# A change to a kernel

A Trainium2 kernel in raw Bass. Each change is traced through the code before it is run; then its result is given, and at the end why.

## The inputs

From the reference program:

~~~python
D_MODEL = 1024
BATCH = 1
SEQ = 256
DEPTH = 2
N_META = 16
D_RNN = D_MODEL
LRU_HEADS = 16
LRU_HEAD_DIM = D_RNN // LRU_HEADS
CONV_A = 4
LRU_C = 8.0
D_CONV = D_MODEL
CONV_B = 3
N_GROUPS = 4
EXPERTS_PER_GROUP = 8
N_EXPERTS = N_GROUPS * EXPERTS_PER_GROUP
TOP_K = 2
D_EXPERT = D_MODEL // 2
BLK = 128
N_MIXERS = 2
N_A_LAYERS = (DEPTH + 1) // 2
N_B_LAYERS = DEPTH // 2
ALPHA = (2.0 * DEPTH) ** 0.25
BETA = (8.0 * DEPTH) ** -0.25
LN_EPS = 1e-5
SSM_GROUP = 16
N_GROUPS_2 = D_MODEL // SSM_GROUP
SSM_STATE = 64
DT_MIN = 1e-3
DT_MAX = 1e-1
N_HEADS = 8
QK_NOPE = 128
QK_ROPE = 64
V_HEAD = 128
Q_LORA = 384
KV_LORA = 256
ROPE_THETA = 10000.0
Q_BLOCK = 128
SM_SCALE = (QK_NOPE + QK_ROPE) ** -0.5
NEG_INF = -1e30
D_FF = 4 * D_MODEL
N_A_LAYERS_2 = DEPTH // 2
N_B_LAYERS_2 = DEPTH - N_A_LAYERS_2
DN_ALPHA = (2 * DEPTH) ** 0.25
DN_BETA = (8 * DEPTH) ** -0.25
RMS_EPS = 1e-6
_drawn_inputs = setup_inputs
def setup_inputs(seed=0):
    out = dict(first_inputs(seed))
    for name, value in second_inputs(seed + 1).items():
        if name != "x":
            out[name + "_2"] = value
    return out
def setup_inputs(seed=0):
    import zlib
    import numpy as np
    out = dict(_drawn_inputs(seed))
    spreads = {}
    factors = {'lru_conv_b': 3.752,
     'lru_b_a': 8.0,
     'lru_b_i': 8.0,
     'moe_b_group': 8.0,
     'moe_b_expert': 7.02,
     'ssm_lam_re_2': 64.0,
     'ssm_lam_im_2': 45.768,
     'ssm_log_dt_2': 46.848,
     'ssm_b_re_2': 63.936,
     'ssm_b_im_2': 64.0,
     'ssm_c_re_2': 64.0,
     'ssm_c_im_2': 64.0,
     'kv_norm_g_2': 8.0,
     'q_norm_g_2': 8.0}
    for name, (base, spread) in spreads.items():
        noise = np.random.default_rng([zlib.crc32(name.encode()), seed]).standard_normal(out[name].shape)
        drawn = base * np.exp(spread * noise) if base else spread * noise
        out[name] = __import__('jax').numpy.asarray(drawn.astype(out[name].dtype))
    for name, factor in factors.items():
        out[name] = (out[name] * factor).astype(out[name].dtype)
    return out
~~~

## The kernel

This version passes the check below. Parts that the changes do not touch are left out, as marked.

~~~python
from contextlib import ExitStack
import math
import numpy as np
import concourse.bass as bass
from concourse import mybir
F32 = mybir.dt.float32
I32 = mybir.dt.int32
U32 = mybir.dt.uint32
ALU = mybir.AluOpType
ACT = mybir.ActivationFunctionType
AX = mybir.AxisListType
P = 128
D = 1024
DC = D // P
NMETA = 16
SEQ = 256
T = NMETA + SEQ
BLOCKS = [(0, NMETA), (NMETA, P), (NMETA + P, P)]
ALPHA = 4.0 ** 0.25
LN_EPS = 1e-5
RMS_EPS = 1e-6
NG, EPG = 4, 8
NE = NG * EPG
DE = D // 2
CAP = 32
ROUND_ROWS = NE * CAP
MAX_ROUNDS = -(-T // CAP)
SLOT = 4096
# ... lines 29 to 35 stand in the diff
TURNS_AT = {10: (0, 1), 11: (2, 3), 12: (4,), 13: (5,), 14: (6,), 15: (7,), 16: (8,), 17: (9,), 18: (10,), 19: (11,),
            20: (12, 13), 21: (14,), 22: (15, 16), 23: (17, 18), 24: (19, 20), 25: (21, 22)}
LH, LHD = 16, 64
SC_BANKS = ((4, 5, 2), (3, 6, 7))
CONV_A, CONV_B = 4, 3
SG, SC, SS = 64, 16, 64
STATE_BANKS = (0, 1, 7)
ST = SG * SS // P
HEADS, NOPE, ROPE, VH = 8, 128, 64, 128
QL, KVL = 384, 256
SM_SCALE = (NOPE + ROPE) ** -0.5
DFF = 4 * D
NPAIR = DFF // P // 2
BIG = 1.0e30
ROUNDER = 1.5 * 2.0 ** 23
TWO_PI = 2.0 * math.pi
PI2_A = 6.28125
PI2_B = float(np.float32(np.round((TWO_PI - PI2_A) * 2.0 ** 21) / 2.0 ** 21))
PI2_C = TWO_PI - PI2_A - PI2_B
PI_IN = 3.1415925
def first_and_second_block(nc, a, out):
    tab_dram = nc.dram_tensor("s5_tables", [3, P, SLOT], F32).ap()
    ctx = ExitStack()
    with ctx:
        def sb(name, shape, dt=F32):
            return ctx.enter_context(nc.sbuf_tensor(name, shape, dt))
        moe_blocks = [[0, 1, 2], [1, 2]]
        ln_blocks = {"mix0": [0, 1, 2], "ffn0": [1, 2], "mix1": [1, 2], "ffn1": [1, 2],
                     "s5": [1, 2], "mlp0": [1, 2], "mla": [1, 2], "mlp1": [1, 2]}
        ln_order = list(ln_blocks)
        shared, base = {}, {}
        def share(kind, counts):
            total = 0
            for name, n in counts:
                shared[name], base[name] = kind, total
                total += n
        for kind in ("var", "sd", "normed"):
            share(kind, [(f"{n}_{kind}", len(b)) for n, b in ln_blocks.items()])
        for kind in ("turned", "hT"):
            share(kind, [(f"x_{kind}", 6)] + [(f"{n}_{kind}", 2 * len(b)) for n, b in ln_blocks.items()])
        share("mixed", [(f"{n}_mixed", len(b)) for n, b in ln_blocks.items() if n[:3] not in ("ffn", "mlp")])
# ... lines 77 to 79 left out
        for kind in ("gate_up", "silu", "hid_ready", "hid_turned", "hidT_ready", "down", "y_ready", "weights_in_slots",
                     "combined"):
# ... lines 82 to 87 left out
        for kind in ("logits", "choice", "ranks", "totals", "glog", "gexp", "vdiff", "vexp", "choices_ready",
                     "choices_turned", "choices_flat", "choices_spread", "spread_out", "rounds_known"):
            share(kind, [(f"{kind}{l}", 1) for l in range(2)])
        share("masked", [(f"masked{l}", 3 - l) for l in range(2)])
        for kind in ("ff_pair", "ff_copied", "ff_sq"):
# ... lines 93 to 103 left out
        share("left_ready", [("lru_z", 8), ("sc_z", 8), ("s5_y", 8), ("glu_done", 8), ("oT", 8)])
# ... lines 105 to 108 left out
        share("projected_2", [("lru_gated", 8), ("sc_v", 8), ("s5_bu", DC), ("scores", 2 * HEADS)])
        share("projected_3", [("sc_bg", 8), ("s5_summed", DC), ("weighed", HEADS)])
        sems = {}
        def S(name):
            name = shared.get(name, name)
            if name not in sems:
                sems[name] = nc.alloc_semaphore(name)
            return sems[name]
        def nth(name, count):
            return S(name), base.get(name, 0) + count
        ring = sb("ring", [P, NSLOT, SLOT])
        work = sb("work", [P, 16384])
# ... lines 121 to 127 left out
        before = sb("before", [P, P])
# ... lines 129 to 148 left out
        ps = ctx.enter_context(nc.psum_tensor("ps", [P, 8, 512], F32))
# ... lines 150 to 215 left out
        expert_slots, expert_turn, expert_free, expert_order = {}, {}, {}, {}
        def place_experts(l):
            six = [(at + j) % NSLOT for j in range(6)]
            sets = []
            for b in range(2):
                s = six[3 * b:3 * b + 3]
                down_first = s[0] + 1 != s[1]
                expert_order[l, b] = ("down", "gate", "up") if down_first else ("gate", "up", "down")
                sets.append({k: s[j] for j, k in enumerate(expert_order[l, b])})
            for e in range(NE):
                for kind in ("gate", "up", "down"):
                    if e == EXTRA:
                        expert_slots[l, e, kind] = None
                        continue
                    turned = e if e < EXTRA else e - 1
# ... lines 231 to 250 left out
        def region(start, *shape):
            n = 1
            for x in shape:
                n *= x
            v = work[:, start:start + n]
            if len(shape) == 2:
                return v.rearrange("p (a b) -> p a b", a=shape[0])
            if len(shape) == 3:
                return v.rearrange("p (a b c) -> p a b c", a=shape[0], b=shape[1])
            return v
# ... lines 261 to 321 left out
        same_ch = work[:, 3348 + 64 * 14 + 8:3348 + 64 * 14 + 40]
        shifted = pre_row(0, 3 * P).rearrange("p (k n) -> p k n", k=3)
        skip_d = pre_row(15, ST)
        prod = [pre_row(16 + i, SG) for i in range(4)]
        spread_ch = pre_row(16, P)
        fold, skip_in = pre_row(18, SG), pre_row(19, ST)
        w_tmp = pre_row(16, ST * SC).rearrange("p (s c) -> p s c", c=SC)
        tab_b = region(4884, ST, 2, SS)
        raw_b = work[0:SG, 4884:4884 + 3 * 1024].rearrange("g (i p c) -> g i p c", i=3, c=SC)
        c_lines = region(4884, ST, 2 * SC)
        d_tmp = region(5908, ST, 4 * SC)
        x_tmp = region(7956, SG, SC)
        x_all = region(8980, SG, 4, SC)
        x_flat = work[:, 8980:13076]
        tab_w = region(8980, ST, 2, 4 * SC)
        tab_t = region(13124, ST, 4 * SC)
        b_turned = [region(13124 + 1024 * i, SC, SG) for i in range(2)]
        s5_c = region(15172, 2, DC, SS)
        c_states = [region(15172 + 512 * i, ST, SC) for i in range(2)]
        s5_cos = region(4096, ST, NCH)
        s5_sines = region(6144, 2, ST, NCH)
        s5_decay = region(10240, ST, NCH)
        rot_k, rot_t = region(12288, ST, NCH), region(14336, ST, NCH)
        iota_c = region(3648, NCH)
        s5_u = region(12288, ST, NCH)
        s5_yr = region(14336, ST, NCH)
        s5_p1 = [region(512 * b, 2, 4, NCH) for b in range(2)]
        s5_p2 = [region(1024 + 512 * b, 2, 4, NCH) for b in range(2)]
        s5_v = [region(2048 + 512 * b, 2, 4, NCH) for b in range(2)]
        pick_ch = region(3584, 4, P)
        fold_ch = region(3136, 32)
        pick_back = region(3200, 4, 32)
        s5_h = [t.rearrange("p (i t c) -> p i t c", i=2, t=4) for t in (multi[:, 2048:2560], multi[:, 2560:3072])]
        s5_q1 = [rowb[:, 512 * b:512 * b + 512].rearrange("p (i t c) -> p i t c", i=2, t=4) for b in range(2)]
        s5_q2 = [tmp_a[:, 512 * b:512 * b + 512].rearrange("p (i t c) -> p i t c", i=2, t=4) for b in range(2)]
        s5_g = region(4096, DC, SEQ)
        s5_y = region(12288, DC, SEQ)
        s5_sig = [region(10240 + 256 * b, SEQ) for b in range(2)]
        ff = region(0, DFF // P, SEQ)
        qnT = region(0, HEADS, SEQ)
# ... lines 362 to 368 stand in the diff
        ckvT = region(10880, KVL // P, SEQ)
        cqT = region(11392, QL // P, SEQ)
        cos_t = region(12160, 2, ROPE // 2)
        sin_t = region(12224, 2, ROPE // 2)
        ang = region(12288, 2, ROPE // 2)
        angk = region(12352, 2, ROPE // 2)
        qr_in = region(12416, HEADS, ROPE)
        qr_rot = region(12928, HEADS, ROPE)
        prob = [region(13568 + 256 * b, SEQ) for b in range(2)] + [region(12416 + 256 * b, SEQ) for b in range(2)]
        probT = [region(14080 + 256 * b, 2, P) for b in range(2)]
        sq_sum = region(14592, 64)
        rope_u = region(14656, 512)
        pos_i = sb("pos_i", [P, 2], I32)
        pos_f = sb("pos_f", [P, 2])
        inv_f = region(15168, ROPE // 2)
        g_kv = region(15200, KVL)
        g_q = region(15456, QL)
        qr_rot_b = [qr_rot, qr_in]
        kr2 = region(15840, 2, 2, ROPE)
        block = ctx.enter_context(nc.Block())
        ln_rows = {
            "mix0": (a["ln_g"][0, 0:1], a["ln_b"][0, 0:1]), "ffn0": (a["ln_g"][0, 1:2], a["ln_b"][0, 1:2]),
            "mix1": (a["ln_g"][1, 0:1], a["ln_b"][1, 0:1]), "ffn1": (a["ln_g"][1, 1:2], a["ln_b"][1, 1:2]),
            "s5": (a["ln_mix_g_2"][0:1], a["ln_mix_b_2"][0:1]), "mlp0": (a["ln_ffn_g_2"][0:1], a["ln_ffn_b_2"][0:1]),
            "mla": (a["ln_mix_g_2"][1:2], a["ln_mix_b_2"][1:2]), "mlp1": (a["ln_ffn_g_2"][1:2], a["ln_ffn_b_2"][1:2]),
        }
        def packed(ap):
            return ap.rearrange("t (p k) -> t k p", k=DC)
        def unpacked(ap):
            return ap.rearrange("t (k p) -> t p k", k=DC)
        def two(ap, k):
            return ap.rearrange("t (a b) -> t a b", b=k)
        @block.sync
        def _(sp):
            def slot_free(when):
                if when:
                    sp.wait_ge(*nth(when[0], when[1]))
            def load_experts(l, name):
                w = {"gate": a["moe_w_gate"][l], "up": a["moe_w_up"][l], "down": a["moe_w_down"][l]}
                def load(e, kind):
                    s = expert_slots[l, e, kind]
                    src = w[kind][e]
                    if kind == "down":
                        src = src.rearrange("(g p r) n -> p g (r n)", p=P, r=2)
                    else:
                        src = src.rearrange("(p k) n -> p (k n)", k=DC)
                    if s is not None:
                        dst = ring[:, s, :]
                        slot_free(expert_free[l, e, kind])
                        done = loaded[s]
                    elif kind == "down":
                        dst, done = extra_down[l], S("extra_down")
                    else:
                        dst, done = extra_gu[l][:, SLOT * (kind == "up"):SLOT * (kind == "up") + SLOT], S(f"extra_gu{l}")
                    if kind == "down":
                        dst = dst.rearrange("p (g n) -> p g n", g=2)
                    sp.dma_start(dst, src).then_inc(done, 16)
                for kind in expert_order[l, 0]:
                    load(0, kind)
                if l == 0:
                    sp.wait_ge(*nth("lru_z", DC))
                else:
                    sp.wait_ge(*nth("tabs_stored", 48))
                for kind in ("gate", "up"):
                    load(EXTRA, kind)
                for kind in expert_order[l, 1]:
                    load(1, kind)
# ... lines 436 to 444 stand in the diff
                    sp.wait_ge(*nth(f"down{l}", NE))
                    with sp.Fori(1, rounds) as r:
                        with sp.Fori(0, NE) as e:
                            n = (r - 1) * NE + e
                            sp.wait_ge(*nth(f"more_slots{l}", n + 1))
                            for kind, s in (("gate", 0), ("up", 1), ("down", 2)):
                                src = w[kind][e]
                                if kind == "down":
                                    src = src.rearrange("(g p r) n -> p g (r n)", p=P, r=2)
                                    dst = ring[:, s, :].rearrange("p (g n) -> p g n", g=2)
                                else:
                                    src = src.rearrange("(p k) n -> p (k n)", k=DC)
                                    dst = ring[:, s, :]
                                sp.dma_start(dst, src).then_inc(S(f"more_loaded{l}"), 16)
                        sp.wait_ge(*nth(f"more_used{l}", r * NE))
                        sp.sem_inc(S("more_rounds"), 1)
                sp.end_ifs()
            for b, (t0, n) in enumerate(BLOCKS):
                src = a["meta_tokens"] if b == 0 else a["x"][0, t0 - NMETA:t0 - NMETA + n, :]
                sp.dma_start(hres[0:n, b, :], src).then_inc(S(f"x_loaded{b}"), 16)
            for h, signal in enumerate((S("lru_x0_first"), loaded[place["lru_x0"]])):
                sp.dma_start(ring[:, place["lru_x0"], 2048 * h:2048 * h + 2048].rearrange("p (k n) -> p k n", k=4),
                             plan[0][1][:, 4 * h:4 * h + 4, :]).then_inc(signal, 16)
            vec = [(a["lru_conv_w"][0], 4), (a["lru_conv_b"], 1), (a["lru_b_a"], 1), (a["lru_b_i"], 1),
                   (a["lru_lambda"], 1), (a["sc_conv_w"][0], 3), (a["ssm_d_2"], 1),
                   (a["ln_g"][0, 1:2], 1), (a["ln_b"][0, 1:2], 1)]
            r = 0
            for src, n in vec:
                sp.dma_start(rowb[r:r + n, :], src).then_inc(S("vectors_loaded"), 16)
                r += n
            for i, w in enumerate((a["lru_w_a"][0], a["lru_w_i"][0])):
                for j in range(2):
                    sp.dma_start(w_gates[64 * j:64 * j + 64, i],
                                   w.rearrange("(m j) d e -> j d m e", j=2)[j]).then_inc(S("gates_loaded"), 16)
            names = [entry[0] for entry in plan]
            for name, src, _ in plan[1:]:
                if name in ("experts0", "experts1"):
                    load_experts(int(name[-1]), name)
                    continue
                s = place[name]
# ... lines 485 to 498 left out
        def _(pool):
# ... lines 500 to 545 left out
            pool.wait_ge(*nth("down0", EXTRA + 1))
# ... lines 547 to 552 left out
            pool.wait_ge(*nth("down1", EXTRA + 1))
# ... lines 554 to 587 left out
        def _(pe):
# ... lines 589 to 676 left out
            def combine(l, w, y, wm, first):
                for b in (1, 2):
                    t0 = BLOCKS[b][0] - (0 if l == 0 else NMETA)
                    for q in range(4):
                        r = slice(32 * q, 32 * q + 32)
# ... lines 682 to 887 left out
            def lru_gates(m):
# ... lines 889 to 891 left out
                for i in range(2):
                    for j in range(2):
                        h = slice(64 * j, 64 * j + 64)
# ... lines 895 to 985 left out
            halves = (slice(0, 64), slice(64, 128))
            def s5_inputs(i):
                pe.wait_ge(*nth("ffn1_hT", 2 * i + 2))
                for k in range(CHUNK):
                    for q in range(4):
                        r = slice(32 * q, 32 * q + 32)
# ... lines 992 to 1156 left out
            wkv = slot_view("kv_b", 2, HEADS * (NOPE + VH)).rearrange("p k (h n) -> p k h n", h=HEADS)
            for h in range(HEADS):
# ... lines 1159 to 1177 left out
                    mm.then_inc(S("values"), 1)
            for b in range(2):
                bank = (7, 0)[b]
                pe.wait_ge(*nth("values_out", b + 1))
                for hh in range(2):
                    slot_wait(pe, f"q_b{hh}")
                    w = slot_view(f"q_b{hh}", 3, 768).rearrange("p k (h n) -> p k h n", h=4)
                    for k in range(3):
                        mm = pe.matmul(ps[:, bank, 256 * hh:256 * hh + 256].rearrange("p (h n) -> p h n", h=4),
                                       cqT[:, k, P * b:P * b + P], w[:, k, :, NOPE:NOPE + ROPE],
                                       start=(k == 0), stop=(k == 2), skip_group_check=True)
                mm.then_inc(S("q_rope"), 1)
            def rope_turned():
                for b in range(2):
                    pe.wait_ge(*nth("q_rotated", b + 1))
                    pe.wait_ge(*nth("values_out", 4))
                    for g in range(4):
                        mm = pe.transpose(ps[:, (1, 6)[b], P * g:P * g + P], qr_rot_b[b].rearrange("p h n -> p (h n)")[:, P * g:P * g + P],
                                          ident[:, :])
                    mm.then_inc(S("qr_turned"), 1)
                pe.wait_ge(*nth("k_rotated", 2))
                pe.wait_ge(*nth("q_rotated", 1))
                for b in range(2):
                    mm = pe.transpose(ps[:, 7, P * b:P * b + P], kr2[:, b].rearrange("p a n -> p (a n)"), ident[:, :])
                mm.then_inc(S("kr_turned"), 1)
            for h in range(HEADS):
                name = f"q_b{h // 4}"
                if h == HEADS - 2:
                    rope_turned()
                w = slot_view(name, 3, 768).rearrange("p k (h n) -> p k h n", h=4)
                if h % 2 == 0:
                    pe.wait_ge(*nth("keys_out", h // 2 + 1))
                for k in range(3):
                    mm = pe.matmul(ps[:, 2 + h // 2, SEQ * (h % 2):SEQ * (h % 2) + SEQ], w[:, k, h % 4, 0:NOPE], cqT[:, k, :],
                                   start=(k == 0), stop=(k == 2), skip_group_check=True)
                if h % 2:
                    mm.then_inc(S("queries"), 1)
            pe.wait_ge(*nth("attn_left", 1))
            def scores(u):
                h, b = u // 2, u % 2
# ... lines 1218 to 1226 stand in the diff
                pe.wait_ge(*nth("prob_normed", u + 1))
                if u >= 2:
                    pe.wait_ge(*nth("probT", u - 1))
                for c in range(b + 1):
                    mm = pe.transpose(ps[:, 4 + b, P * c:P * c + P], prob[u % 4][:, P * c:P * c + P], ident[:, :])
                mm.then_inc(S("prob_turned"), 1)
            def weigh(u):
                h, b = u // 2, u % 2
                pe.wait_ge(*nth("probT", u + 1))
                if h >= 2 and b == 0:
                    pe.wait_ge(*nth("oT", h - 1))
                for c in range(b + 1):
                    mm = pe.matmul(ps[:, 6 + h % 2, P * b:P * b + P], val[:, c, VH * h:VH * h + VH], probT[b][:, c, :],
                                   start=(c == 0), stop=(c == b), skip_group_check=True)
                if b == 1:
                    mm.then_inc(S("weighed"), 1)
            for u in range(2 * HEADS + 4):
                if u < 2 * HEADS:
                    scores(u)
                if 3 <= u < 2 * HEADS + 3:
                    turn(u - 3)
                if u >= 4:
                    weigh(u - 4)
            rows_out("mla", [1, 2], ["attn_out0", "attn_out1"], oT, NMETA, "oT")
            mlp(1, "mla")
        @block.scalar
        def _(act):
            A = nc.scalar.activation
            step = [0]
            def link(ins):
                step[0] += 1
                ins.then_inc(S("act_step"), 1)
                act.wait_ge(*nth("act_step", step[0]))
            def evac_turned(n, blocks, bank=0, only=None):
                for i, b in enumerate(blocks):
                    if only is not None and i != only:
                        continue
                    t0, m = BLOCKS[b]
                    for h in range(2):
                        j = 2 * i + h
                        act.wait_ge(*nth(f"{n}_turned", j + 1))
                        if n == "ffn1":
                            A(hT[:, 4 * h:4 * h + 4, NMETA:T].rearrange("p m (k c) -> p m k c", k=CHUNK)[:, :, :, 32 * i:32 * i + 32],
                              ps[:, bank + j % 2, :].rearrange("p (m c k) -> p m k c", m=4, k=CHUNK), ACT.Copy).then_inc(S(f"{n}_hT"), 1)
                            continue
                        A(hT[:, 4 * h:4 * h + 4, t0:t0 + m], ps[:, bank + j % 2, :].rearrange("p (c n) -> p c n", c=4)[:, :, 0:m],
                          ACT.Copy).then_inc(S(f"{n}_hT"), 1)
# ... lines 1274 to 1280 left out
            def s5_constants(e):
# ... lines 1282 to 1292 left out
                for n in TURNS_AT.get(e, ()):
                    if 1 <= n <= 4:
                        act.wait_ge(*nth("prep_turned", n + 1))
                        A(b_turned[(n - 1) // 2][:, 8 * ((n - 1) % 2):8 * ((n - 1) % 2) + 8, :],
                          ps[:, 6, :].rearrange("p (c g) -> p c g", c=8), ACT.Copy).then_inc(S("prep_out"), 1)
                    if 7 <= n <= 8:
                        act.wait_ge(*nth("prep_turned", n + 1))
                        A(c_states[n - 7], ps[:, 6, :].rearrange("p (s c) -> p s c", c=SC), ACT.Copy, scale=(1.0, -1.0)[n - 7])\
                            .then_inc(S("prep_out"), 1)
                    if 12 <= n <= 14:
                        act.wait_ge(*nth("prep_turned", n + 1))
                        A(tab_t[:, :, SC * (14 - n):SC * (15 - n)], ps[:, 6, :].rearrange("p (s c) -> p s c", s=ST), ACT.Copy)\
                            .then_inc(S("prep_out"), 1)
                    if n >= 15:
# ... lines 1307 to 1309 left out
                        A(tab_b[:, 4 * (n - 15):4 * (n - 15) + 4], ps[:, 6, :].rearrange("p (s i n) -> p s i n", s=4, i=2), ACT.Copy)\
# ... lines 1311 to 1321 left out
            def s5_inputs_out(i):
                u_of = s5_u.rearrange("p (m q) c -> p q m c", q=4)
                act.wait_ge(*nth("s5_spread", i + 1))
                A(u_of[:, 0:2, :, 32 * i:32 * i + 32], ps[:, 4 * i:4 * i + 2, 0:SEQ].rearrange("p q (m c) -> p q m c", m=DC), ACT.Copy)\
                    .then_inc(S("s5_u_act"), 1)
            def moe(l):
# ... lines 1328 to 1330 left out
                if l == 0:
                    act.wait_ge(*nth("meta_quads", 1))
                    for hf in range(2):
                        A(meta_quads[:, 512 * hf:512 * hf + 512], ps[:, 2 + hf, :], ACT.Copy).then_inc(S("quads_out"), 1)
# ... lines 1335 to 1345 left out
                def rows_kept(n, bank):
                    act.wait_ge(*nth(f"rows_picked{l}", n + 1))
                    A(picked_rows[n % 2], ps[:, bank, :], ACT.Copy).then_inc(S(f"rows_out{l}"), 1)
                for h in range(2):
                    rows_kept(h, 6 - h)
                for h in range(2):
                    act.wait_ge(*nth(f"dispatched{l}", h + 1))
                    A(xT[0][:, 4 * h:4 * h + 4, :], ps[:, 6 - h, :].rearrange("p (k s) -> p k s", k=4), ACT.Copy)\
                        .then_inc(S(f"xT_ready{l}"), 1)
                for e in range(NE):
# ... lines 1356 to 1358 left out
                    if e == 0:
                        act.wait_ge(*nth(f"choices_turned{l}", 1))
                        A(flat[:, 0:nt], ps[0:4, 5, 0:nt], ACT.Copy).then_inc(S(f"choices_flat{l}"), 1)
                    act.wait_ge(*nth(f"hid_turned{l}", e + 1))
                    A(hidT[b], ps[:, 4 + b, 256:256 + P], ACT.Copy).then_inc(S(f"hidT_ready{l}"), 1)
                    if e == 0:
                        act.wait_ge(*nth(f"choices_spread{l}", 1))
                        A(spread[:, :, 0:nt], ps[:, 0:4, 0:nt], ACT.Copy).then_inc(S(f"spread_out{l}"), 1)
                    if j >= 2 and g + 1 < NGRP:
# ... lines 1368 to 1370 left out
                        A(xT[(g + 1) % 2][:, 4 * h:4 * h + 4, :], ps[:, 6, :].rearrange("p (k s) -> p k s", k=4), ACT.Copy)\
                            .then_inc(S(f"xT_ready{l}"), 1)
                    if l == 0 and e == 0:
                        act.wait_ge(*nth("meta_turned", 1))
                        A(meta_h[:, :, :], ps[:, 6, 0:DC * NMETA].rearrange("p (c t) -> p c t", c=DC), ACT.Copy).then_inc(S("meta_out"), 1)
# ... lines 1376 to 1380 left out
                with act.If(rounds > 1):
                    with act.Fori(1, rounds) as r:
                        with act.Fori(0, NE) as e:
                            n = (r - 1) * NE + e
                            act.wait_ge(*nth(f"more_dispatched{l}", n + 1))
                            A(xT[0][:, :, 0:CAP], ps[:, 6, 0:DC * CAP].rearrange("p (k s) -> p k s", k=DC), ACT.Copy)\
# ... lines 1387 to 1390 left out
                            A(hidT[0], ps[:, 4, 256:256 + P], ACT.Copy).then_inc(S(f"more_hidT{l}"), 1)
# ... lines 1392 to 1412 left out
            for j in range(DC):
                act.wait_ge(*nth("lru_proj", j + 1))
                A(lru_x[:, j, PAD_A:PAD_A + T], ps[:, 2 + j % 4, 0:T], ACT.Copy).then_inc(S("lru_evac"), 1)
# ... lines 1416 to 1419 left out
            for j in range(DC, 2 * DC):
                act.wait_ge(*nth("lru_proj", j + 1))
                A(lru_y[:, j - DC, :], ps[:, 2 + j % 4, 0:T], ACT.Copy if j < DC + 4 else ACT.Gelu_apprx_tanh)\
# ... lines 1423 to 1432 left out
            for m in range(DC):
# ... lines 1434 to 1436 left out
                A(sc_cg[m % 2], ps[:, SC_BANKS[m % 2][0], 0:TC], ACT.Copy).then_inc(S("sc_cg_out"), 1)
            moe(1)
            for g in range(DC + 1):
                if g < DC:
                    act.wait_ge(*nth("s5_summed", g + 1))
                    A(s5_yr[:, 4 * g:4 * g + 4, :], ps[:, 2 + g % 3, 0:SEQ].rearrange("p (t c) -> p t c", t=4), ACT.Copy).then_inc(S("s5_y"), 1)
# ... lines 1443 to 1453 left out
            def mlp(layer, before_):
                for i in range(2):
                    deviations(before_, only=i)
                    evac_turned(before_, [1, 2], only=i)
                for j in range(NPAIR):
                    act.wait_ge(*nth(f"ff_pair{layer}", j + 1))
                    if j >= 4:
                        act.wait_ge(*nth(f"ff_sq{layer}", j - 3))
                    A(ff_p1[j % 4], pair_part(j, 1), ACT.Copy).then_inc(S(f"ff_copied{layer}"), 1)
            mlp(0, "s5")
            for i in range(2):
                deviations("mlp0", only=i)
                evac_turned("mlp0", [1, 2], only=i)
            act.wait_ge(*nth("angles", 1))
            A(sin_t, ang, ACT.Sin).then_inc(S("a_tab"), 1)
            A(angk, ang, ACT.Abs).then_inc(S("a_tab"), 1)
            act.wait_ge(*nth("a_tab", 2))
            A(cos_t, angk, ACT.Sin, scale=-1.0, bias=eps_t[:, 1:2]).then_inc(S("a_tab"), 1)
            for b in range(2):
                for i, (bank, n, full, dst) in enumerate(((2, KVL, KVL + ROPE, ckv), (4, QL, QL, cq))):
                    act.wait_ge(*nth("latent", 2 * b + i + 1))
                    A(dst[:, b, :], ps[:, bank + b, 0:full], ACT.Copy).then_inc(S("latent_out"), 1)
                    A(val[:, 0, 0:n], ps[:, bank + b, 0:n], ACT.Square, accum_out=sq_sum[:, 2 * i + b:2 * i + b + 1])\
                        .then_inc(S("latent_sq"), 1)
                    act.wait_ge(*nth("latent_sq", 2 * b + i + 1))
                    if b == 1:
                        A(sq_sum[:, 4 + 2 * i:6 + 2 * i], sq_sum[:, 2 * i:2 * i + 2], ACT.Sqrt, scale=1.0 / n, bias=eps_t[:, 2:3])\
                            .then_inc(S("latent_rms"), 1)
            act.wait_ge(*nth("ckv_turned", 1))
            A(ckvT, ps[:, 0, :].rearrange("p (k n) -> p k n", k=2), ACT.Copy).then_inc(S("ckvT"), 1)
            for j in range(4):
                act.wait_ge(*nth("keys", j + 1))
                A(knT[:, 2 * j:2 * j + 2, :], ps[:, 2 + j, :].rearrange("p (h n) -> p h n", h=2), ACT.Copy).then_inc(S("keys_out"), 1)
            act.wait_ge(*nth("cq_turned", 1))
            A(cqT[:, 0:2, :], ps[:, 1, :].rearrange("p (k n) -> p k n", k=2), ACT.Copy).then_inc(S("cqT_a"), 1)
            A(cqT[:, 2, :], ps[:, 6, 0:256], ACT.Copy).then_inc(S("cqT_a"), 1)
            act.wait_ge(*nth("cqT_a", 2))
            act.sem_inc(S("cqT"), 1)
            def qr_evac():
                for b in range(2):
                    act.wait_ge(*nth("qr_turned", b + 1))
# ... lines 1495 to 1519 stand in the diff
        def _(dve):
            V = nc.vector
            step = [0]
            def link(ins):
                step[0] += 1
                ins.then_inc(S("dve_step"), 1)
                dve.wait_ge(*nth("dve_step", step[0]))
            def statistics(n, i, b):
                m = BLOCKS[b][1]
                x = tmps[i % 2][0:m, :]
                V.bn_stats(stats[0:m, i, 0:6], x[:, 0:512])
                link(V.bn_stats(stats[0:m, i, 6:12], x[:, 512:1024]))
                V.bn_aggr(mean_var[0:m, i, 0:2], stats[0:m, i, :]).then_inc(S(f"{n}_var"), 1)
            def normalised(n, i, b, write):
                m = BLOCKS[b][1]
                x = tmps[i % 2][0:m, :]
                if i == 0:
                    dve.wait_ge(*nth("rows_ready", 2 * (ln_order.index(n) + 1)))
                dve.wait_ge(*nth(f"{n}_var", i + 1))
                link(V.scalar_tensor_tensor(out=x, in0=x, scalar=mean_var[0:m, i, 0:1], in1=gain_bc[0:m, :],
                                            op0=ALU.subtract, op1=ALU.mult))
                dve.wait_ge(*nth(f"{n}_sd", i + 1))
                link(V.reciprocal(mean_var[0:m, i, 3:4], mean_var[0:m, i, 2:3]))
                src, dst, bias = write(x, hres[0:m, b, :], bias_bc[0:m, :])
                V.scalar_tensor_tensor(out=dst, in0=src, scalar=mean_var[0:m, i, 3:4], in1=bias, op0=ALU.mult, op1=ALU.add)\
                    .then_inc(S(f"{n}_normed"), 1)
            def plain(x, dst, bias):
                return x, dst, bias
            def to_packed(x, dst, bias):
                return packed(x), two(dst, P), packed(bias)
            def mix_norm(n, write=plain):
                blocks = ln_blocks[n]
                for i, b in enumerate(blocks):
                    m = BLOCKS[b][1]
                    dve.wait_ge(*nth(f"{n}_mixed", i + 1))
                    link(V.scalar_tensor_tensor(out=tmps[i % 2][0:m, :], in0=hres[0:m, b, :], scalar=ALPHA,
                                                in1=ps[0:m, 2 + 2 * b:4 + 2 * b, :].rearrange("p a n -> p (a n)"),
                                                op0=ALU.mult, op1=ALU.add))
                    statistics(n, i, b)
                    normalised(n, i, b, write)
# ... lines 1560 to 1710 left out
            def prep_powers():
                dve.wait_ge(*nth("prep_turned", 1))
                for h in range(2):
                    r = slice(64 * h, 64 * h + 64)
# ... lines 1715 to 1773 left out
            def s5_constants(e):
# ... lines 1775 to 1778 left out
                for n in TURNS_AT.get(e, ()):
# ... lines 1780 to 1789 left out
                    elif n in (10, 11):
                        dve.wait_ge(*nth("prep_turned", n + 1))
                        for h in range(2):
                            r = slice(64 * h, 64 * h + 64)
# ... lines 1794 to 1853 left out
            def moe(l):
# ... lines 1855 to 1918 left out
                if l == 0:
                    V_x = meta_x.rearrange("p (q h) t -> p h q t", h=2)
                    tail = slice(NMETA - NTAIL, NMETA)
# ... lines 1922 to 1962 left out
            for q in range(4):
                r = slice(32 * q, 32 * q + 32)
# ... lines 1965 to 2147 left out
                link(V.tensor_tensor(t1, b12, b11, ALU.subtract))
                V.tensor_tensor(b12, b22, b12, ALU.subtract)
                link(V.tensor_tensor(t2, b22, t1, ALU.subtract))
                V.tensor_tensor(t4, b21, t2, ALU.subtract).then_inc(S(f"ff_weights{layer}"), 1)
            def first_tokens(layer, before_):
                a11, a12, a22 = hT_b[0][:, 0:4], hT_b[0][:, 4:8], hT_b[1][:, 4:8]
                dve.wait_ge(*nth(f"{before_}_hT", 4))
                link(V.tensor_tensor(ff_s1, ff_s3, a22, ALU.add))
                V.tensor_tensor(ff_s3, a11, ff_s3, ALU.subtract)
                link(V.tensor_tensor(ff_s2, ff_s1, a11, ALU.subtract))
                V.tensor_tensor(ff_s4, a12, ff_s2, ALU.subtract).then_inc(S(f"ff_tokens{layer}"), 1)
            def join(layer, j):
                two_ = lambda t: t.rearrange("p (a n) -> p a n", a=2)
                one = lambda t: t.unsqueeze(1).to_broadcast([P, 2, P])
                even, odd, u = ff[:, 2 * j, :], ff[:, 2 * j + 1, :], two_(ff_u)
                dve.wait_ge(*nth(f"ff_copied{layer}", j + 1))
                link(V.tensor_tensor(two_(even), one(ff_p1[j % 4]), two_(pair_part(j, 2, 2)), ALU.add))
                link(V.tensor_tensor(u, one(even[:, P:2 * P]), two_(pair_part(j, 5, 2)), ALU.add))
                V.tensor_tensor(odd[:, 0:P], u[:, 0], pair_part(j, 3), ALU.add)
                link(V.tensor_tensor(ff[:, 2 * j:2 * j + 2, P:2 * P], one(u[:, 1]), two_(pair_part(j, 4, 2)), ALU.add))
                both = ff[:, 2 * j:2 * j + 2, :]
                V.scalar_tensor_tensor(out=both, in0=both, scalar=0.0, in1=both, op0=ALU.max, op1=ALU.mult).then_inc(S(f"ff_sq{layer}"), 1)
            def mlp(layer, before_):
                first_tokens(layer, before_)
                first_weights(layer, 2)
                for j in range(NPAIR):
                    join(layer, j)
                    if j == 1:
                        first_weights(layer, 3)
                    elif j % 2 and 5 <= j < 12:
                        first_weights(layer, (j + 3) // 2)
                    elif j in (13, 15):
                        piece_sums(layer, (j - 13) // 2)
                for j in range(2, 8):
                    piece_sums(layer, j)
                mlp_norm(layer)
            for p_ in range(2):
                first_weights(0, p_)
            mix_norm("s5")
            mlp(0, "s5")
# ... lines 2188 to 2193 stand in the diff
            link(V.tensor_scalar(angk, angk, ROUNDER, None, ALU.subtract))
            for c in (PI2_A, PI2_B, PI2_C):
                link(V.scalar_tensor_tensor(out=ang, in0=angk, scalar=-c, in1=ang, op0=ALU.mult, op1=ALU.add))
            V.tensor_scalar(ang, ang, PI_IN, -PI_IN, ALU.min, ALU.max).then_inc(S("angles"), 1)
            def rotate(x, dst, nh, b):
                h = ROPE // 2
                c = cos_t[:, b:b + 1, :].to_broadcast([P, nh, h])
                s = sin_t[:, b:b + 1, :].to_broadcast([P, nh, h])
                u = [rope_u[:, 256 * i:256 * i + nh * h].rearrange("p (g n) -> p g n", g=nh) for i in range(2)]
                V.tensor_tensor(u[0], x[:, :, 0:h], c, ALU.mult)
                link(V.tensor_tensor(u[1], x[:, :, h:ROPE], s, ALU.mult))
                link(V.tensor_tensor(dst[:, :, 0:h], u[0], u[1], ALU.subtract))
                V.tensor_tensor(u[0], x[:, :, 0:h], s, ALU.mult)
                link(V.tensor_tensor(u[1], x[:, :, h:ROPE], c, ALU.mult))
                return V.tensor_tensor(dst[:, :, h:ROPE], u[0], u[1], ALU.add)
            def latent_norm(i):
                x, n, g, sem_ = ((ckv, KVL, g_kv, "kv_normed"), (cq, QL, g_q, "q_normed"))[i]
                dve.wait_ge(*nth("latent_rms", i + 1))
                dve.wait_ge(*nth("latent_out", 3 + i))
                link(V.reciprocal(sq_sum[:, 8 + 2 * i:10 + 2 * i], sq_sum[:, 4 + 2 * i:6 + 2 * i]))
                for b in range(2):
                    V.scalar_tensor_tensor(out=x[:, b, 0:n], in0=x[:, b, 0:n], scalar=sq_sum[:, 8 + 2 * i + b:9 + 2 * i + b],
                                           in1=g, op0=ALU.mult, op1=ALU.mult).then_inc(S(sem_), 1)
            latent_norm(0)
            dve.wait_ge(*nth("a_tab", 3))
            for b in range(2):
                link(rotate(ckv[:, b:b + 1, KVL:KVL + ROPE], kr2[:, b, 0:1, :], 1, b))
                V.tensor_copy(kr2[:, b, 1, :], kr2[:, b, 0, :]).then_inc(S("k_rotated"), 1)
            latent_norm(1)
            for j in range(4):
                dve.wait_ge(*nth("values", j + 1))
                b, hh = j // 2, j % 2
                V.tensor_copy(val[:, b, 512 * hh:512 * hh + 512], ps[:, (7, 0, 1, 6)[j], :]).then_inc(S("values_out"), 1)
            for b in range(2):
                dve.wait_ge(*nth("q_rope", b + 1))
                src = ps[:, (7, 0)[b], :].rearrange("p (h n) -> p h n", h=HEADS)
                rotate(src, qr_rot_b[b], HEADS, b).then_inc(S("q_rotated"), 1)
                dve.wait_ge(*nth("q_rotated", b + 1))
            dve.wait_ge(*nth("attn_left", 1))
            def mask_and_max(u):
                b = u % 2
                n = P * (b + 1)
                dve.wait_ge(*nth("scores", u + 1))
                if u >= 4:
                    dve.wait_ge(*nth("prob_turned", u - 3))
                x = prob[u % 4]
                sc = ps[:, (2 + u % 4) % 4, :]
                d_ = slice(P * b, P * b + P)
                if b == 1:
                    V.tensor_scalar(x[:, 0:P], sc[:, 0:P], SM_SCALE, None, ALU.mult)
                link(V.scalar_tensor_tensor(out=x[:, d_], in0=sc[:, d_], scalar=SM_SCALE, in1=causal, op0=ALU.mult, op1=ALU.add))
                V.tensor_reduce(sq_sum[:, 16 + u:17 + u], x[:, 0:n], AX.X, ALU.max, negate=True).then_inc(S("score_max"), 1)
            def normalise(u):
                b = u % 2
                n = P * (b + 1)
                dve.wait_ge(*nth("prob_exp", u + 1))
                link(V.reciprocal(sq_sum[:, 32 + u:33 + u], sq_sum[:, 32 + u:33 + u]))
# ... lines 2251 to 2265 stand in the diff
            mlp(1, "mla")
def kernel(**inputs):
    import numpy as _np
    import concourse.bacc as _bacc
    from concourse import mybir as _mybir
    from concourse.bass_utils import run_bass_kernel_spmd as _run
    nc = _bacc.Bacc("TRN2", target_bir_lowering=False, num_devices=1)
    arrays, args = {}, {}
    for name, value in inputs.items():
        v = _np.ascontiguousarray(value)
        arrays[f"in_{name}"] = v
        args[name] = nc.dram_tensor(f"in_{name}", v.shape, _mybir.dt.from_np(v.dtype), kind="ExternalInput").ap()
    freq = _np.array([10000.0 ** (-i / 32) for i in range(32)], _np.float32)
    arrays["const_inv_freq"] = freq
    args["inv_freq"] = nc.dram_tensor("const_inv_freq", freq.shape, F32, kind="ExternalInput").ap()
    out = nc.dram_tensor("out_0", (1, SEQ, D), F32, kind="ExternalOutput").ap()
    first_and_second_block(nc, args, out)
    r = _run(nc, [arrays], core_ids=[0])
    return r.results[0]["out_0"]
~~~

## The check

Each version is built for the chip and then run in the instruction-level simulator with its race detector on. The run must end, and the outputs must be finite and agree with the reference within bounds. A version can fail by a data race, a semaphore race, a deadlock, NaN or inf, wrong values, a read of memory that it has not written, or a refusal by the build. The simulator fills memory that was never written with NaN and refuses most reads of bytes that still belong to an earlier tile.

## Change 1, to the kernel above

~~~diff
--- before.py
+++ after.py
@@ -29,7 +29,7 @@
 NSLOT = 6
 GROUP = 4
 NGRP = NE // GROUP
-EXTRA = 2
+EXTRA = 5
 KEEP_AT = (4, 5)
 CHUNK = 4
 NCH = SEQ // CHUNK
@@ -362,7 +362,7 @@
         knT = region(2048, HEADS, SEQ)
         val = region(4096, 2, HEADS * VH)
         qrT = region(6144, HEADS // 2, SEQ)
-        krT = region(7168, SEQ)
+        krT = [region(7168, SEQ), region(16096, SEQ)]
         oT = region(8192, HEADS, SEQ)
         ckv = region(9472, 2, KVL + ROPE)
         cq = region(10112, 2, QL)
@@ -436,9 +436,10 @@
                 if l == 0:
                     sp.wait_ge(*nth("mix0_mixed", 3))
                 load(EXTRA, "down")
-                for e in range(EXTRA + 1, NE):
-                    for kind in expert_order[l, (e - 1) % 2]:
-                        load(e, kind)
+                for e in range(2, NE):
+                    if e != EXTRA:
+                        for kind in expert_order[l, (e if e < EXTRA else e - 1) % 2]:
+                            load(e, kind)
                 sp.wait_ge(*nth(f"rounds_known{l}", 1))
                 rounds = sp.value_load(rounds_i[0:1, l:l + 1], min_val=1, max_val=MAX_ROUNDS)
                 with sp.If(rounds > 1):
@@ -1218,9 +1219,8 @@
                 if u >= 4:
                     pe.wait_ge(*nth("score_max", u - 3))
                 n = P * (b + 1)
-                r = slice(64 * (h % 2), 64 * (h % 2) + 64)
                 pe.matmul(ps[:, (2 + u % 4) % 4, 0:n], qnT[:, h, P * b:P * b + P], knT[:, h, 0:n], start=True, stop=False)
-                pe.matmul(ps[:, (2 + u % 4) % 4, 0:n], qrT[r, h // 2, P * b:P * b + P], krT[r, 0:n], start=False, stop=True)\
+                pe.matmul(ps[:, (2 + u % 4) % 4, 0:n], qrT[:, h // 2, P * b:P * b + P], krT[h % 2][:, 0:n], start=False, stop=True)\
                     .then_inc(S("scores"), 1)
             def turn(u):
                 b = u % 2
@@ -1495,25 +1495,32 @@
                     A(qrT[:, :, P * b:P * b + P], ps[:, (1, 6)[b], :].rearrange("p (g n) -> p g n", g=4), ACT.Copy)\
                         .then_inc(S("queries_out"), 1)
                 act.wait_ge(*nth("kr_turned", 1))
-                A(krT, ps[:, 7, 0:SEQ], ACT.Copy).then_inc(S("queries_out"), 1)
+                act.wait_ge(*nth("kr_zeros", 1))
+                for i in range(2):
+                    r = slice(64 * i, 64 * i + 64)
+                    A(krT[i][r], ps[r, 7, 0:SEQ], ACT.Copy).then_inc(S("queries_out"), 1)
             for j in range(4):
                 if j == 3:
                     qr_evac()
                 act.wait_ge(*nth("queries", j + 1))
                 A(qnT[:, 2 * j:2 * j + 2, :], ps[:, 2 + j, :].rearrange("p (h n) -> p h n", h=2), ACT.Copy).then_inc(S("queries_out"), 1)
-            act.wait_ge(*nth("queries_out", 7))
+            act.wait_ge(*nth("queries_out", 8))
             act.sem_inc(S("attn_left"), 1)
-            for u in range(2 * HEADS + 3):
+            for u in range(2 * HEADS + 5):
                 if u < 2 * HEADS:
                     n = P * (u % 2 + 1)
                     act.wait_ge(*nth("score_max", u + 1))
                     A(prob[u % 4][:, 0:n], prob[u % 4][:, 0:n], ACT.Exp, bias=sq_sum[:, 16 + u:17 + u], scale=1.0,
                       accum_out=sq_sum[:, 32 + u:33 + u]).then_inc(S("prob_exp"), 1)
-                if u >= 3:
+                if 3 <= u < 2 * HEADS + 3:
                     v = u - 3
                     act.wait_ge(*nth("prob_turned", v + 1))
                     A(probT[v % 2][:, 0:v % 2 + 1, :], ps[:, 4 + v % 2, 0:P * (v % 2 + 1)].rearrange("p (c n) -> p c n", n=P),
                       ACT.Copy).then_inc(S("probT"), 1)
+                if u >= 6 and u % 2 == 0:
+                    h = (u - 6) // 2
+                    act.wait_ge(*nth("weighed", h + 1))
+                    A(oT[:, h, :], ps[:, 6 + h % 2, 0:SEQ], ACT.Copy).then_inc(S("oT"), 1)
             mlp(1, "mla")
             deviations("mlp1")
         @block.vector
@@ -2188,6 +2195,8 @@
             dve.wait_ge(*nth("pos_loaded", 32))
             dve.wait_ge(*nth("attn_bc", 3))
             link(V.tensor_copy(pos_f[:, :], pos_i[:, :]))
+            V.memset(krT[0][64:128], 0.0)
+            V.memset(krT[1][0:64], 0.0).then_inc(S("kr_zeros"), 1)
             for b in range(2):
                 link(V.tensor_scalar(ang[:, b, :], inv_f, pos_f[:, b:b + 1], None, ALU.mult))
             link(V.tensor_scalar(angk, ang, 1.0 / TWO_PI, ROUNDER, ALU.mult, ALU.add))
@@ -2251,15 +2260,12 @@
                 V.tensor_scalar(prob[u % 4][:, 0:n], prob[u % 4][:, 0:n], sq_sum[:, 32 + u:33 + u], None, ALU.mult).then_inc(S("prob_normed"), 1)
             causal = region(12416 + 512, P)
             link(V.tensor_scalar(causal, before[:, :], -BIG, None, ALU.mult))
-            for u in range(2 * HEADS + 5):
+            for u in range(2 * HEADS + 2):
+                if 2 <= u:
+                    normalise(u - 2)
                 if u < 2 * HEADS:
                     mask_and_max(u)
-                if 2 <= u < 2 * HEADS + 2:
-                    normalise(u - 2)
-                if u >= 6 and u % 2 == 0:
-                    h = (u - 6) // 2
-                    dve.wait_ge(*nth("weighed", h + 1))
-                    V.tensor_copy(oT[:, h, :], ps[:, 6 + h % 2, 0:SEQ]).then_inc(S("oT"), 1)
+            dve.wait_ge(*nth("weighed", HEADS))
             for p_ in range(2):
                 first_weights(1, p_)
             mix_norm("mla")
~~~

### Trace

1. Hunks in order.
 - `EXTRA` 2 → 5: the expert held outside the ring.
 - `krT` becomes two tiles, at work columns 7168 and 16096.
 - The SP expert loop starts at 2 and skips `EXTRA`.
 - `scores`: the rope matmul uses all 128 partitions of `qrT` and `krT[h % 2]`.
 - ACT: waits on `kr_zeros`, copies `krT` in two halves, waits `queries_out` 8, runs 21 trips and evacuates `oT` from banks 6 and 7.
 - DVE: two memsets that signal `kr_zeros`.
 - DVE: loop of 18 trips, `normalise` before `mask_and_max`, `oT` copy removed, one final wait on `weighed`.

2. Ring turns. `place_experts` computes `turned = e if e < EXTRA else e - 1`. The new loop uses `expert_order[l, (e if e < EXTRA else e - 1) % 2]`. Trips: e=2 set 0, e=3 set 1, e=4 set 0, e=5 skipped, e=6 gives 5 so set 1, e=31 gives 30 so set 0. The alternation is unbroken and agrees with the placement. Experts 0 and 1 load earlier; the extra gate, up and down load once each.

3. Does anything overwrite expert 5's weights while they wait longer? Pool's printed guards, `pool.wait_ge(*nth("down0", EXTRA + 1))` and the one for `down1`, move to 6 with the constant. The addresses of `extra_gu` and `extra_down`, and the DVE preparation for e below 10, are left out. The first printed `TURNS_AT` trip is 10, after expert 5. No printed line makes a consumer need a Pool load before `down0` reaches 6, so no fault is shown here.

4. Address of the new tile. `kr2` is `region(15840, 2, 2, ROPE)`: 256 columns, ending at 16096. `krT[1]` occupies 16096..16351, inside 16384. `g_q` ends at 15840. `s5_c` and `c_states` reach 16196, but belong to S5. `krT[0]` at 7168..7423 lies inside `ff` (0..8191). Can a memset hit `ff` under PE's down matmuls? The memsets follow DVE's mlp(0), which ends in `mlp_norm`; its body is left out, but it normalises the down product of both blocks, so those matmuls are finished. DVE is also the printed writer of `ff`.

5. Values of the split. `kr2` holds the rotated key twice (a = 0, 1), so its transpose puts the key on partitions 0..63 and again on 64..127 of bank 7. ACT copies `ps[r, 7, 0:SEQ]` to `krT[i][r]`: tile 0 gets the lower half, tile 1 the upper. The memsets zero `krT[0][64:128]` and `krT[1][0:64]`. `qrT[:, h // 2]` carries the even head on the lower partitions and the odd head on the upper ones. Head 0 meets key below and zero above; head 7 meets zero below and key above. Both partners are finite, so the zeros add nothing. All 128 partitions of both tiles are written.

6. Does one increment cover both memsets? The first has none; the second starts at partition 0 after an output at 64. The Trainium skill's Vector engine page models an instruction whose output start quadrant differs from the last as held until earlier ones finish. The signal therefore covers both. ACT waits for it before its copies, then `attn_left` passes the order to PE. The memsets precede `angles`, for which ACT waits earlier, so this adds no cycle.

7. Count on `queries_out`: two from the qr loop, two from the new copies, four from `qnT`: 8, as awaited. Waiting for 7 would have missed one. `attn_left` still goes up once, and both PE and DVE wait for 1.

8. ACT loop bounds. Exp at u=0..15; probT for v=u-3 at u=3..18, v=0..15; `oT` at even u=6..20, h=0..7. PE raises `weighed` to h+1 in weigh(2h+1), trip 2h+5. At u=6, ACT needs trip 5, whose weigh(1) needs probT 2 from ACT trip 4. At u=20 it needs trip 19, whose weigh(15) needs probT 16 from ACT trip 18. No wait points to a later ACT trip.

9. Does the `oT` wait stall ACT against PE's reuse of the bank? weigh(4) at PE trip 8 waits `oT` 1, produced at ACT trip 6. Generally weigh(2h), trip 2h+4, needs evac h-2 at ACT trip 2h+2, which needs PE trip 2h+1. ACT's Exp(2h+2) needs scores(2h+2), ahead of that weigh on PE. The order is acyclic.

10. DVE order. Trip 6: normalise(4) needs Exp(4), ACT trip 4; mask_and_max(6) needs `prob_turned` 3, from turn(2) in PE trip 5, which needs normalise(2) from DVE trip 4. turn(w) at PE trip w+3 needs probT w-1, from ACT trip w+1. Trips 0 and 1 only mask; trips 16 and 17 normalise 14 and 15. The swap touches different `prob` tiles, u-2 and u modulo 4. A cycle through ACT, DVE and PE does not form.

11. PSUM banks. ACT reads bank 6 + h%2 after `weighed` h+1; PE next writes that bank for head h+2, behind `oT` h+1. The other head uses the other bank. Banks 6 and 7 are drained of rope results before `attn_left`. Score banks stay guarded by `score_max`. Every `oT` operand is fp32 PSUM to SBUF on ACT, which is legal.

12. `oT` covers 8192..10239 and overlaps `ckv` from h=5 and part of `cq`. Could ACT overwrite a live latent? Their last readers finish before `attn_left`, and ACT's write follows the weighing of those heads. `oT` shares `left_ready`; the earlier groups finish before attention, and within `oT` ACT is the only writer. `rows_out` waits under the same name.

13. The removed DVE copy carried `weighed` waits. The new `dve.wait_ge(*nth("weighed", HEADS))` keeps the strongest before `first_weights(1, p_)`, so mlp(1) buffers cannot overwrite tiles PE still reads for attention.

14. `kr_zeros` takes one more semaphore; the total cannot be formed from the printed lines.

15. Weighing: no fault follows from the printed lines. The riskiest new access is the PE read of the zeroed halves of `krT`, closed by `act.wait_ge(*nth("kr_zeros", 1))` followed by `queries_out` 8 and `attn_left`. The longer life of the extra expert's buffers is the residual doubt. The forecast is a pass.

Verdict before the run: it passes the check (chance of passing: 77 in 100).

### Result

The version passed the check.

## Why change 1 passed

A near version failed with a data race:

~~~text
RaceCondition: Single-core race (core 0)
WRITE(work) without proper synchronization with prior op READ(work) which is PE instruction #6222, but this WRITE is only synchronized with PE instructions through #6214.
Prior Instruction I-8399 :  PE Matmult wait:S[probT]>=14 out=[dt.float32@ps_set+3200:[[4096, 128], [1, 128]]] in=[dt.float32@work_set+14336:[[16384, 128], [1, 128]], dt.float32@work_set+4864:[[16384, 128], [1, 128]]] start_tensor_calc=True stop_tensor_calc=False tile_size=(128, 128) tile_position=(0, 0) 
[cut]
~~~

From that version to this one:

~~~diff
--- before.py
+++ after.py
@@ -2266,4 +2266,5 @@
                 if u < 2 * HEADS:
                     mask_and_max(u)
+            dve.wait_ge(*nth("weighed", HEADS))
             for p_ in range(2):
                 first_weights(1, p_)
~~~

The change moves the `oT` evacuation from DVE to ACT. The old DVE loop waited `weighed` h + 1 for each head, the last time for 8, so DVE could not pass attention before PE's last `weigh`. With the copy gone, DVE's latest PE wait inside the loop is `scores` 16. The line that restores the order is `dve.wait_ge(*nth("weighed", HEADS))`: the eighth increment sits on the last matmul of `weigh(15)`, and the Trainium skill's TensorE page says matmuls complete in program order.

The near version lacks only that line. Its prior read is `weigh(13)`: it waits `probT` 14, reads 14336 (`probT[1]`) and 4864 (`val`, head 6), and writes bank 6 from column 128 (3072 + 128 = 3200). Counting PE instructions after the second matmul of `scores(15)`: `turn(12)` 1, `weigh(11)` 2, `turn(13)` 2, `weigh(12)` 1, `turn(14)` 1, then the first of `weigh(13)`, eight on. That fits #6214 and #6222.

The writer is cut from the message. It is likely in `first_weights(1, p_)`, the next DVE call, whose buffer address is left out. The rule comes from the message: a write to `work` must be synchronized with the earlier PE read.

The trace in hindsight. Step 13 decided it: it listed the waits removed with the DVE copy and closed them with the line the near version lacks. Steps 3 and 14, the `left_ready` part of step 12 and the `mlp_norm` part of step 4 rest on left-out lines; step 13 also takes the overlap with mlp(1) buffers without printed addresses, which the near run supports. The pass settles the semaphore total and, in the simulator only, the residual doubt over the extra expert's buffers and the count of 8 on `queries_out`. Step 6 relies on the skill's model of held Vector instructions; behaviour on the chip was not run.

To carry over. When an evacuation moves from one engine to another, list the waits the old engine loses and check that it still waits for the last reader before its next writes to shared working memory.
